# SSD chunk scan: the output is computed channel-major without transposes, the causal mask moves from the decay to the C·B product, and the cross-chunk term joins the same accumulation

A Trainium2 kernel in Tile, reviewed for correctness before it was run.

## The reference

~~~python
import math
import jax, jax.numpy as jnp
from jax import lax
import numpy as np
D_MODEL = 1024
BATCH = 1
SEQ = 256
DEPTH = 2
N_MIXERS = 2
N_MLA = (DEPTH + 1) // 2
N_SSD = DEPTH // 2
N_SUB = 3
EPS = 1e-6
D_FF = 2816
MLA_HEADS = 16
Q_LORA = 384
KV_LORA = 256
QK_NOPE = 64
QK_ROPE = 32
QK_HEAD = QK_NOPE + QK_ROPE
V_HEAD = 64
MLA_A_DIM = Q_LORA + KV_LORA + QK_ROPE
ROPE_THETA = 10000.0
Q_BLOCK = 128
MAX_POS_OFFSET = 1024
SSD_EXPAND = 2
D_INNER = SSD_EXPAND * D_MODEL
SSD_HEAD_DIM = 64
SSD_HEADS = D_INNER // SSD_HEAD_DIM
SSD_GROUPS = 4
SSD_STATE = 128
CONV_WIDTH = 4
CHUNK = 128
CONV_DIM = D_INNER + 2 * SSD_GROUPS * SSD_STATE
IN_PROJ_DIM = 2 * D_INNER + 2 * SSD_GROUPS * SSD_STATE + SSD_HEADS
DT_MIN = 0.001
DT_MAX = 0.1
kernel_name = 'hybrid_mla_ssd_macaron_adaln'
def rms_norm(x, gain):
    xf = x.astype(jnp.float32)
    y = xf * lax.rsqrt(jnp.mean(xf * xf, axis=-1, keepdims=True) + EPS)
    return (y * gain.astype(jnp.float32)).astype(x.dtype)
def modulate(x, gain, mod):
    return rms_norm(x, gain) * (1 + mod[:, None, 1]) + mod[:, None, 0]
def swiglu(h, w_gu, w_down):
    g, u = jnp.split(h @ w_gu, 2, axis=-1)
    return (jax.nn.silu(g) * u) @ w_down
def rope_tables(positions):
    inv = 1.0 / (ROPE_THETA ** (jnp.arange(0, QK_ROPE, 2, dtype=jnp.float32) / QK_ROPE))
    ang = positions.astype(jnp.float32)[..., None] * inv
    return jnp.cos(ang), jnp.sin(ang)
def apply_rope(x, cos, sin):
    x1, x2 = jnp.split(x, 2, axis=-1)
    cos = cos[:, :, None].astype(x.dtype)
    sin = sin[:, :, None].astype(x.dtype)
    return jnp.concatenate([x1 * cos - x2 * sin, x1 * sin + x2 * cos], axis=-1)
def causal_block_attention(q, k, v):
    Bn, S, H, Dh = q.shape
    Dv = v.shape[-1]
    nb = S // Q_BLOCK
    scale = Dh ** -0.5
    qb = q.reshape(Bn, nb, Q_BLOCK, H, Dh).transpose(1, 0, 3, 2, 4)
    kt = k.transpose(0, 2, 1, 3)
    vt = v.transpose(0, 2, 1, 3)
    k_pos = jnp.arange(S)
    def one_block(args):
        q_blk, i = args
        s = jnp.einsum('bhqd,bhkd->bhqk', q_blk, kt, preferred_element_type=jnp.float32) * scale
        q_pos = i * Q_BLOCK + jnp.arange(Q_BLOCK)
        s = jnp.where(k_pos[None, :] <= q_pos[:, None], s, -jnp.inf)
        p = jax.nn.softmax(s, axis=-1).astype(vt.dtype)
        return jnp.einsum('bhqk,bhkd->bhqd', p, vt)
    o = lax.map(one_block, (qb, jnp.arange(nb)))
    return o.transpose(1, 0, 3, 2, 4).reshape(Bn, S, H, Dv)
def mla_mixer(h, cos, sin, w_a, q_a_gain, kv_a_gain, w_qb, w_kvb, q_gain, k_gain, w_o):
    Bn, S, _ = h.shape
    q_lat, kv_lat, k_rope = jnp.split(h @ w_a, [Q_LORA, Q_LORA + KV_LORA], axis=-1)
    q = (rms_norm(q_lat, q_a_gain) @ w_qb).reshape(Bn, S, MLA_HEADS, QK_HEAD)
    kv = (rms_norm(kv_lat, kv_a_gain) @ w_kvb).reshape(Bn, S, MLA_HEADS, QK_NOPE + V_HEAD)
    k_nope, v = jnp.split(kv, [QK_NOPE], axis=-1)
    k_rope = jnp.broadcast_to(k_rope[:, :, None, :], (Bn, S, MLA_HEADS, QK_ROPE))
    k = jnp.concatenate([k_nope, k_rope], axis=-1)
    q = rms_norm(q, q_gain)
    k = rms_norm(k, k_gain)
    q = jnp.concatenate([q[..., :QK_NOPE], apply_rope(q[..., QK_NOPE:], cos, sin)], axis=-1)
    k = jnp.concatenate([k[..., :QK_NOPE], apply_rope(k[..., QK_NOPE:], cos, sin)], axis=-1)
    o = causal_block_attention(q, k, v)
    return o.reshape(Bn, S, MLA_HEADS * V_HEAD) @ w_o
def causal_depthwise_conv(u, w, b):
    out = lax.conv_general_dilated(
        u, w[:, None, :].astype(u.dtype), window_strides=(1,), padding=[(CONV_WIDTH - 1, 0)],
        dimension_numbers=('NWC', 'WIO', 'NWC'), feature_group_count=u.shape[-1])
    return out + b
def ssd_chunked_scan(x, dt, A, Bm, Cm):
    Bn, S, H, P = x.shape
    G, N = Bm.shape[2], Bm.shape[3]
    K = H // G
    nc = S // CHUNK
    f32 = jnp.float32
    xdt = (x.astype(f32) * dt[..., None]).reshape(Bn, nc, CHUNK, G, K, P)
    a = (dt * A).reshape(Bn, nc, CHUNK, G, K).transpose(0, 1, 3, 4, 2)
    Bc = Bm.astype(f32).reshape(Bn, nc, CHUNK, G, N)
    Cc = Cm.astype(f32).reshape(Bn, nc, CHUNK, G, N)
    a_cum = jnp.cumsum(a, axis=-1)
    seg = a_cum[..., :, None] - a_cum[..., None, :]
    causal = jnp.tril(jnp.ones((CHUNK, CHUNK), dtype=bool))
    decay_ls = jnp.exp(jnp.where(causal, seg, -jnp.inf))
    cb = jnp.einsum('bclgn,bcsgn->bcgls', Cc, Bc)
    y_diag = jnp.einsum('bcgls,bcgkls,bcsgkp->bclgkp', cb, decay_ls, xdt)
    decay_to_end = jnp.exp(a_cum[..., -1:] - a_cum)
    states = jnp.einsum('bclgn,bcgkl,bclgkp->bcgkpn', Bc, decay_to_end, xdt)
    chunk_decay = jnp.exp(a_cum[..., -1])
    def step(carry, inp):
        st, dec = inp
        return carry * dec[..., None, None] + st, carry
    init = jnp.zeros((Bn, G, K, P, N), f32)
    _, prev = lax.scan(step, init, (states.transpose(1, 0, 2, 3, 4, 5), chunk_decay.transpose(1, 0, 2, 3)))
    prev = prev.transpose(1, 0, 2, 3, 4, 5)
    y_off = jnp.einsum('bclgn,bcgkpn,bcgkl->bclgkp', Cc, prev, jnp.exp(a_cum))
    return (y_diag + y_off).reshape(Bn, S, H, P).astype(x.dtype)
def ssd_mixer(h, w_in, conv_w, conv_b, dt_bias, a_log, d_skip, norm_gain, w_out):
    Bn, S, _ = h.shape
    z, xbc, dt = jnp.split(h @ w_in, [D_INNER, D_INNER + CONV_DIM], axis=-1)
    xbc = jax.nn.silu(causal_depthwise_conv(xbc, conv_w, conv_b))
    xs, Bm, Cm = jnp.split(xbc, [D_INNER, D_INNER + SSD_GROUPS * SSD_STATE], axis=-1)
    xs = xs.reshape(Bn, S, SSD_HEADS, SSD_HEAD_DIM)
    Bm = Bm.reshape(Bn, S, SSD_GROUPS, SSD_STATE)
    Cm = Cm.reshape(Bn, S, SSD_GROUPS, SSD_STATE)
    dt = jax.nn.softplus(dt.astype(jnp.float32) + dt_bias.astype(jnp.float32))
    A = -jnp.exp(a_log.astype(jnp.float32))
    y = ssd_chunked_scan(xs, dt, A, Bm, Cm)
    y = (y + d_skip[:, None] * xs).reshape(Bn, S, D_INNER)
    g = (y * jax.nn.silu(z)).reshape(Bn, S, SSD_GROUPS, D_INNER // SSD_GROUPS)
    g = rms_norm(g, norm_gain.reshape(SSD_GROUPS, D_INNER // SSD_GROUPS)).reshape(Bn, S, D_INNER)
    return g @ w_out
def setup_inputs(seed: int = 0) -> dict:
    key = jax.random.key(seed)
    ks = jax.random.split(key, 32)
    f32 = jnp.float32
    def nrm(k, shape, fan_in, mult=1.0):
        return jax.random.normal(k, shape, f32) * (mult * fan_in ** -0.5)
    def gain(k, shape):
        return 1.0 + 0.02 * jax.random.normal(k, shape, f32)
    x = jax.random.normal(ks[0], (BATCH, SEQ, D_MODEL), f32)
    c = jax.random.normal(ks[1], (BATCH, D_MODEL), f32)
    positions = (jax.random.randint(ks[2], (BATCH, 1), 0, MAX_POS_OFFSET, dtype=jnp.int32)
                 + jnp.arange(SEQ, dtype=jnp.int32)[None, :])
    norm_gain = gain(ks[3], (DEPTH, N_SUB, D_MODEL))
    ada_w = nrm(ks[4], (DEPTH, D_MODEL, N_SUB * 3 * D_MODEL), D_MODEL, 0.5)
    ada_b = 0.02 * jax.random.normal(ks[5], (DEPTH, N_SUB * 3 * D_MODEL), f32)
    ffn_w_gu = nrm(ks[6], (DEPTH, 2, D_MODEL, 2 * D_FF), D_MODEL)
    ffn_w_down = nrm(ks[7], (DEPTH, 2, D_FF, D_MODEL), D_FF)
    mla_w_a = nrm(ks[8], (N_MLA, D_MODEL, MLA_A_DIM), D_MODEL)
    mla_q_a_gain = gain(ks[9], (N_MLA, Q_LORA))
    mla_kv_a_gain = gain(ks[10], (N_MLA, KV_LORA))
    mla_w_qb = nrm(ks[11], (N_MLA, Q_LORA, MLA_HEADS * QK_HEAD), Q_LORA)
    mla_w_kvb = nrm(ks[12], (N_MLA, KV_LORA, MLA_HEADS * (QK_NOPE + V_HEAD)), KV_LORA)
    mla_q_gain = gain(ks[13], (N_MLA, QK_HEAD))
    mla_k_gain = gain(ks[14], (N_MLA, QK_HEAD))
    mla_w_o = nrm(ks[15], (N_MLA, MLA_HEADS * V_HEAD, D_MODEL), MLA_HEADS * V_HEAD)
    ssd_w_in = nrm(ks[16], (N_SSD, D_MODEL, IN_PROJ_DIM), D_MODEL)
    ssd_conv_w = nrm(ks[17], (N_SSD, CONV_WIDTH, CONV_DIM), CONV_WIDTH)
    ssd_conv_b = 0.02 * jax.random.normal(ks[18], (N_SSD, CONV_DIM), f32)
    dt0 = jnp.exp(jax.random.uniform(ks[19], (N_SSD, SSD_HEADS), f32, math.log(DT_MIN), math.log(DT_MAX)))
    ssd_dt_bias = dt0 + jnp.log(-jnp.expm1(-dt0))
    ssd_a_log = jnp.log(jax.random.uniform(ks[20], (N_SSD, SSD_HEADS), f32, 1.0, 16.0))
    ssd_d = gain(ks[21], (N_SSD, SSD_HEADS))
    ssd_norm_gain = gain(ks[22], (N_SSD, D_INNER))
    ssd_w_out = nrm(ks[23], (N_SSD, D_INNER, D_MODEL), D_INNER)
    return {
        'x': x, 'c': c, 'positions': positions,
        'norm_gain': norm_gain, 'ada_w': ada_w, 'ada_b': ada_b,
        'ffn_w_gu': ffn_w_gu, 'ffn_w_down': ffn_w_down,
        'mla_w_a': mla_w_a, 'mla_q_a_gain': mla_q_a_gain, 'mla_kv_a_gain': mla_kv_a_gain,
        'mla_w_qb': mla_w_qb, 'mla_w_kvb': mla_w_kvb, 'mla_q_gain': mla_q_gain,
        'mla_k_gain': mla_k_gain, 'mla_w_o': mla_w_o,
        'ssd_w_in': ssd_w_in, 'ssd_conv_w': ssd_conv_w, 'ssd_conv_b': ssd_conv_b,
        'ssd_dt_bias': ssd_dt_bias, 'ssd_a_log': ssd_a_log, 'ssd_d': ssd_d,
        'ssd_norm_gain': ssd_norm_gain, 'ssd_w_out': ssd_w_out,
    }
def reference(x, c, positions, norm_gain, ada_w, ada_b, ffn_w_gu, ffn_w_down,
              mla_w_a, mla_q_a_gain, mla_kv_a_gain, mla_w_qb, mla_w_kvb, mla_q_gain,
              mla_k_gain, mla_w_o, ssd_w_in, ssd_conv_w, ssd_conv_b, ssd_dt_bias,
              ssd_a_log, ssd_d, ssd_norm_gain, ssd_w_out):
    Bn = x.shape[0]
    cos, sin = rope_tables(positions)
    mods = jnp.einsum('bd,lde->lbe', jax.nn.silu(c), ada_w) + ada_b[:, None, :]
    mods = mods.reshape(DEPTH, Bn, N_SUB, 3, D_MODEL)
    for i in range(DEPTH):
        m = mods[i]
        j = i // N_MIXERS
        h = modulate(x, norm_gain[i, 0], m[:, 0])
        x = x + 0.5 * m[:, None, 0, 2] * swiglu(h, ffn_w_gu[i, 0], ffn_w_down[i, 0])
        h = modulate(x, norm_gain[i, 1], m[:, 1])
        if i % N_MIXERS == 0:
            y = mla_mixer(h, cos, sin, mla_w_a[j], mla_q_a_gain[j], mla_kv_a_gain[j], mla_w_qb[j],
                          mla_w_kvb[j], mla_q_gain[j], mla_k_gain[j], mla_w_o[j])
        else:
            y = ssd_mixer(h, ssd_w_in[j], ssd_conv_w[j], ssd_conv_b[j], ssd_dt_bias[j], ssd_a_log[j],
                          ssd_d[j], ssd_norm_gain[j], ssd_w_out[j])
        x = x + m[:, None, 1, 2] * y
        h = modulate(x, norm_gain[i, 2], m[:, 2])
        x = x + 0.5 * m[:, None, 2, 2] * swiglu(h, ffn_w_gu[i, 1], ffn_w_down[i, 1])
    return x
_drawn_inputs = setup_inputs
def setup_inputs(seed=0):
    import zlib
    import numpy as np
    out = dict(_drawn_inputs(seed))
    spreads = {}
    factors = {'norm_gain': 5.158,
     'mla_q_a_gain': 8.0,
     'mla_kv_a_gain': 8.0,
     'mla_q_gain': 8.0,
     'mla_k_gain': 8.0,
     'ssd_conv_b': 33.437,
     'ssd_d': 64.0,
     'ssd_norm_gain': 55.3}
    for name, (base, spread) in spreads.items():
        noise = np.random.default_rng([zlib.crc32(name.encode()), seed]).standard_normal(out[name].shape)
        drawn = base * np.exp(spread * noise) if base else spread * noise
        out[name] = __import__('jax').numpy.asarray(drawn.astype(out[name].dtype))
    for name, factor in factors.items():
        out[name] = (out[name] * factor).astype(out[name].dtype)
    return out
~~~

## The kernel before

This version passed the check below.

Parts that the change does not touch are left out, as marked.

~~~python
from contextlib import ExitStack
import concourse.bass as bass
import concourse.tile as tile
from concourse import mybir
from concourse.masks import make_identity
F32 = mybir.dt.float32
F32R = mybir.dt.float32r
BF16 = mybir.dt.bfloat16
I32 = mybir.dt.int32
AF = mybir.ActivationFunctionType
ALU = mybir.AluOpType
AX = mybir.AxisListType
D = 1024
T = 256
NK = D // 128
DFF = 2816
NJ = DFF // 128
NX = T + 2
EPS = 1e-6
HEADS = 16
SSD_HEADS = 32
RAW_COLS = 2048
RAW_BUFS = 5
W_BUFS = 5
AHEAD = 2
NSLOT = 35
NDEF = 6
ZRAW = 13
SETUP_AT = 15
ADA_AT = (20, 4, 16, 20, 0)
BIG_NEG = -1e30
SSD_ORDER = "ccccczzcz" + "ccczccczz" + "ccczcccz" * 2 + "zzzzzz"
SSD_STEPS = (1, 1)
SSD_EARLY = 5
SSD_EVERY = 4
SSD_HOOKS = 13
MLA_EVERY = 2
PROBS_ACT = (1,)
SDEF = 5
DT_AT = 6
OPENING = (("a", 0), ("a", 1), ("w", 0), ("w", 1), ("a", 2), ("w", 2), ("w", 3), ("a", 3))
CONSTS = (("adab", 144), ("ng", 48), ("latg", 5), ("qkg_col", 2), ("qkg_row", 64), ("inv", 16), ("convw", 96),
# ... lines 43 to 53 left out
class Trunk:
    def __init__(self, ctx, tc, a, out):
        self.tc, self.nc, self.a, self.out = tc, tc.nc, a, out
        self.p = ctx.enter_context(tc.tile_pool(name="sb", bufs=1))
        self.ps_pool = ctx.enter_context(
            tc.tile_pool(name="ps", bufs=8, space=bass.MemoryType.PSUM))
# ... lines 60 to 64 left out
    def bank(self):
        return self.ps_pool.tile([128, 512], F32, name=self.name("bank"), tag="bank", bufs=8)
    def slot(self, dt=F32, cols=512):
        return self.p.tile([128, cols], dt, name=self.name("sl"), tag="sl", bufs=NSLOT)
    def t1(self):
        return self.p.tile([128, T], F32, name=self.name("t1"), tag="t1", bufs=8)
    def t3(self, cols=384):
        return self.p.tile([128, cols], F32, name=self.name("t3"), tag="t3", bufs=10)
    def small(self, shape, tag, bufs=2, dt=F32):
        return self.p.tile(shape, dt, name=self.name(tag), tag=tag, bufs=bufs)
    def const(self, shape, nm, dt=F32):
        return self.p.tile(shape, dt, name=nm, tag=nm, bufs=1)
# ... lines 77 to 138 left out
    def prefetch(self, upto=RAW_BUFS):
        while self.next_load < len(self.seq) and self.live < upto:
# ... lines 141 to 143 left out
            raw = self.p.tile([128, RAW_COLS], F32, name=self.name("raw"), tag="raw", bufs=RAW_BUFS)
# ... lines 145 to 164 left out
    def split_next(self, in_slots=False):
# ... lines 166 to 176 left out
        else:
            hi = self.p.tile([128, D], F32R, name=self.name("whi"), tag="whi", bufs=W_BUFS)
            lo = self.p.tile([128, D], F32R, name=self.name("wlo"), tag="wlo", bufs=W_BUFS)
# ... lines 180 to 236 left out
    def mm3(self, out, sta, mov, start, stop):
# ... lines 238 to 240 left out
        mm(out, sta[1], mov[0], start=False, stop=stop)
    def proj(self, ps, w, X, M=128, ks=range(NK), first=True, last=True):
        n = X[0][0].shape[-1]
        for k in ks:
# ... lines 245 to 303 left out
    def table(self, name):
        self.order(self.nc.scalar.preload_act_table_set(name))
    def order(self, ins):
        self.tc.keep_in_program_order(ins)
    def sumsq(self, m):
# ... lines 309 to 329 left out
    def norm_chunks(self, s, R, ms):
# ... lines 331 to 338 left out
        return [self.split_act(t) for t in ts]
    def rstd_cols(self, sqs, n, late=False):
        nc = self.nc
        ps = self.bank()
# ... lines 343 to 360 left out
    def spread_row(self, r):
        ps = self.spread(r)
        R = self.small([128, T], "R", 1)
# ... lines 364 to 425 left out
    def ffn(self, s):
        H = []
# ... lines 428 to 435 left out
        else:
            X = self.Xn
# ... lines 438 to 441 left out
        for j in range(j0, NJ):
            if s == 0 and j == SETUP_AT:
                self.mla_setup()
            if s and j == NDEF:
                X = X2
# ... lines 447 to 463 left out
    def open_first(self):
# ... lines 465 to 472 left out
        R = self.spread_row(self.rstd_cols(sqs, D, late=True))
# ... lines 474 to 480 left out
        for n, (kind, u) in enumerate(OPENING):
            if kind == "a":
# ... lines 483 to 489 left out
                for m in (2 * u, 2 * u + 1):
                    self.order(nc.scalar.activation(out=xn[m], in_=xn[m], func=AF.Identity,
                                                    scale=self.scol[0][:, m:m + 1], bias=self.mod[:, 0, m:m + 1]))
                X += [self.split_act(xn[m]) for m in (2 * u, 2 * u + 1)]
                new = [(t, range(2 * u, 2 * u + 2)) for t in range(len(tiles))]
# ... lines 495 to 505 left out
    def mla_setup(self):
# ... lines 507 to 511 left out
        self.gcol = self.const([128, 1], "gcol")
        self.order(nc.vector.tensor_tensor(out=self.gcol, in0=colg[:, 0:1], in1=colg[:, 1:2], op=ALU.mult))
        pos = self.const([128, 2], "pos")
        self.order(nc.vector.tensor_copy(out=pos, in_=self.posi))
        ang = self.const([128, 2, 16], "ang")
        nc.vector.tensor_tensor(out=ang, in0=pos.rearrange("p (c o) -> p c o", o=1).broadcast_to([128, 2, 16]),
                                in1=inv.rearrange("p (o d) -> p o d", o=1).broadcast_to([128, 2, 16]), op=ALU.mult)
        kk = self.const([128, 2, 16], "angk")
        magic = 12582912.0
# ... lines 521 to 524 left out
        pi = 3.1415925
        nc.vector.tensor_scalar(out=ang, in0=ang, scalar1=pi, scalar2=-pi, op0=ALU.min, op1=ALU.max)
        sin = self.const([128, 2, 16], "sin")
        cos = self.const([128, 2, 16], "cos")
# ... lines 529 to 533 left out
        for i in range(2):
            t1 = self.const([128, 2, 32], f"ropec{i}")
            t2 = self.const([128, 2, 32], f"ropes{i}")
            g1 = rowg[:, i:i + 1, 0:16].broadcast_to([128, 2, 16])
            g2 = rowg[:, i:i + 1, 16:32].broadcast_to([128, 2, 16])
            nc.vector.tensor_tensor(out=t1[:, :, 0:16], in0=cos, in1=g1, op=ALU.mult)
            nc.vector.tensor_tensor(out=t1[:, :, 16:32], in0=cos, in1=g2, op=ALU.mult)
            nc.vector.scalar_tensor_tensor(out=t2[:, :, 0:16], in0=sin, scalar=-1.0, in1=g2, op0=ALU.mult, op1=ALU.mult)
            nc.vector.tensor_tensor(out=t2[:, :, 16:32], in0=sin, in1=g1, op=ALU.mult)
            self.rt.append((t1, t2))
        self.identb = self.const([128, 128], "identb", BF16)
        self.order(nc.vector.tensor_copy(out=self.identb, in_=self.ident))
        m0 = self.t1()[:, 0:128]
        self.order(nc.gpsimd.memset(m0, 0.0))
        nc.gpsimd.affine_select(out=m0, in_=m0, pattern=[[-1, 128]], compare_op=ALU.is_ge, fill=BIG_NEG, base=0,
                                channel_multiplier=1)
        self.maskq = self.const([128, 128], "maskq", BF16)
        nc.vector.tensor_copy(out=self.maskq, in_=m0)
    def rope(self, out, in_, tab, n):
        nc = self.nc
        t1, t2 = tab
        a, b = [self.small([128, 128], "rope", 4)[:, 0:n * 32].rearrange("p (h d) -> p h d", d=32) for _ in range(2)]
        nc.vector.tensor_tensor(out=a, in0=in_, in1=t1, op=ALU.mult)
        nc.vector.tensor_tensor(out=b[:, :, 0:16], in0=in_[:, :, 16:32], in1=t2[:, :, 0:16], op=ALU.mult)
        nc.vector.tensor_tensor(out=b[:, :, 16:32], in0=in_[:, :, 0:16], in1=t2[:, :, 16:32], op=ALU.mult)
        nc.vector.tensor_tensor(out=out, in0=a, in1=b, op=ALU.add)
    def rsqrt(self, v):
# ... lines 561 to 563 left out
        nc.scalar.activation(out=y, in_=v, func=AF.Ln)
        nc.scalar.activation(out=y, in_=y, func=AF.Exp, scale=-0.5)
        nc.vector.tensor_tensor(out=t, in0=y, in1=y, op=ALU.mult)
        nc.vector.tensor_tensor(out=t, in0=t, in1=v, op=ALU.mult)
# ... lines 568 to 570 left out
    def latent(self, ps, R, g):
        nc = self.nc
        bc = self.bias_col(ps)
        tk = self.t1()
        nc.vector.tensor_tensor(out=tk, in0=ps[:, 0:T], in1=R, op=ALU.mult)
        sq = self.t3(T)
        nc.scalar.activation(out=sq, in_=tk, func=AF.Square, bias=bc)
        nc.vector.tensor_scalar(out=tk, in0=tk, scalar1=bc, scalar2=self.qag[:, g:g + 1], op0=ALU.add, op1=ALU.mult)
        return self.split_act(tk), sq
    def tok_proj(self, n, c, lats, ws):
        ps = self.bank()
        t = slice(c * 128, (c + 1) * 128)
        for k, ((lh, ll), w) in enumerate(zip(lats, ws)):
            self.mm3(ps[:, 0:n], (lh[:, t], ll[:, t]), w, start=(k == 0), stop=(k == len(lats) - 1))
        return ps
    def heads_t(self, src):
        ps = self.bank()
        for i in range(2):
            for c in range(2):
                o = i * 256 + c * 128
                self.transpose(out=ps[0:96, o:o + 128], in_=src[c][i], identity=self.ident)
        return ps
    def heads_evac(self, ps, gain):
        t = self.slot()
        if gain is None:
            self.nc.scalar.copy(out=t[0:96, :], in_=ps[0:96, :])
        else:
            self.nc.scalar.activation(out=t[0:96, :], in_=ps[0:96, :], func=AF.Copy, scale=gain)
        return t
    def mla(self, s):
# ... lines 601 to 603 left out
        X = self.Xn
        def c2(t, n):
            return t.rearrange("p (c o) -> p c o", o=1).broadcast_to([128, 2, n])
        def h4(t, d):
            return t.rearrange("p (h o) -> p h o", o=1).broadcast_to([128, t.shape[-1], d])
        kvp = self.proj_first(X, [128, 128])
        r = self.rstd_cols([self.ssum], D)
        rp = self.bank()
        self.proj(rp, self.piece(), X, 32)
        R = self.spread_row(r)
# ... lines 614 to 617 left out
        self.proj(qp[1], self.piece(), X)
        kr = self.t1()
        nc.vector.tensor_tensor(out=kr[0:32], in0=rp[0:32, 0:T], in1=R[0:32], op=ALU.mult)
        nc.vector.tensor_scalar(out=kr[0:32], in0=kr[0:32], scalar1=rp[0:32, T:T + 1], scalar2=None, op0=ALU.add)
# ... lines 622 to 626 left out
        for c in range(2):
            self.transpose(out=krp[:, c * 32:(c + 1) * 32], in_=kr[0:32, c * 128:(c + 1) * 128],
                                identity=self.ident[0:32, 0:32])
        q.append(self.latent(qp[1], R, 3))
        kvl = [z for z, _ in kv]
# ... lines 632 to 636 left out
        krt = self.small([128, 2, 32], "krt", 1)
        nc.scalar.copy(out=krt, in_=krp[:, 0:64].rearrange("p (c d) -> p c d", d=32))
        sr = self.small([128, 2], "sr", 1)
        junk = self.small([128, 32], "junk", 1)
# ... lines 641 to 649 left out
        S = self.small([128, 2, 16], "kS", 1)
        RK, A1 = [None, None], [None, None]
        def k_sq(half):
            for c in range(2):
                sq = self.slot()
                nc.scalar.activation(out=sq, in_=kp[half][c], func=AF.Square)
                nc.vector.reduce_sum(out=S[:, c, half * 8:(half + 1) * 8], in_=sq.rearrange("p (h d) -> p h d", d=64),
# ... lines 657 to 665 left out
        def k_tok(quad):
            half, i2 = divmod(quad, 2)
            hs = slice(i2 * 4, i2 * 4 + 4)
            KK = []
            for c in range(2):
                kk = self.t3().rearrange("p (h d) -> p h d", d=96)
                nc.vector.tensor_tensor(out=kk[:, :, 0:64],
                                        in0=kp[half][c].rearrange("p (h d) -> p h d", d=64)[:, hs],
                                        in1=h4(A1[half][:, c, hs], 64), op=ALU.mult)
                nc.vector.tensor_tensor(out=kk[:, :, 64:96], in0=rr[:, c:c + 1, :].broadcast_to([128, 4, 32]),
                                        in1=h4(RK[half][:, c, hs], 32), op=ALU.mult)
                KK.append(kk)
# ... lines 678 to 680 left out
        KT, QT, V = [], {}, [[None, None], [None, None]]
# ... lines 682 to 684 left out
        def v_evac(half, vp):
            for c in range(2):
                V[c][half] = self.slot()
                nc.scalar.activation(out=V[c][half], in_=vp[c], func=AF.Copy, scale=rkv[:, c:c + 1])
        ql = [z for z, _ in q]
# ... lines 690 to 695 left out
        def q_evac(quad, c, ps):
# ... lines 697 to 699 left out
            pv = ps[:, 0:384].rearrange("p (h d) -> p h d", d=96)
            sq = self.t3()
            nc.scalar.activation(out=sq, in_=ps[:, 0:384], func=AF.Square)
            qq = self.t3().rearrange("p (h d) -> p h d", d=96)
            nc.scalar.copy(out=qq[:, :, 0:64], in_=pv[:, :, 0:64])
            self.rope(qq[:, :, 64:96], pv[:, :, 64:96],
                      [t[:, c:c + 1, :].broadcast_to([128, 4, 32]) for t in self.rt[0]], 4)
            nc.vector.reduce_sum(out=SSQ[quad][:, c, :], in_=sq.rearrange("p (h d) -> p h d", d=96), axis=AX.X)
            QQ[quad].append(qq)
# ... lines 709 to 732 left out
        p1 = q_proj(0, 1)
        b0 = quad_t(kk0)
        q_evac(0, 0, p0)
        kk2 = k_tok(2)
        p0 = q_proj(1, 0)
        kt_evac(b0)
        b1 = quad_t(kk1)
        q_evac(0, 1, p1)
# ... lines 741 to 752 left out
        def scores(h):
# ... lines 754 to 757 left out
            ps = SC[h] = self.bank()
            self.matmul(ps[:, 0:256], qt[:, 128:256], kt, start=True, stop=False)
            self.matmul(ps[:, 128:256], self.identb, self.maskq, start=False, stop=True)
            self.matmul(ps[:, 256:384], qt[:, 0:128], kt[:, 0:128], start=True, stop=False)
            self.matmul(ps[:, 256:384], self.identb, self.maskq, start=False, stop=True)
        def softmax(h):
            quad, hh = divmod(h, 4)
# ... lines 765 to 772 left out
            P = self.t3()
            for c, sl in ((1, slice(0, 256)), (0, slice(256, 384))):
                nc.scalar.activation(out=P[:, sl], in_=ps[:, sl], func=AF.Exp, bias=mx[:, c:c + 1],
                                     scale=cq[:, c, hh:hh + 1], accum_out=DEN[quad][:, c, hh:hh + 1])
            SC[h] = P
        def probs_t(h):
            P = SC.pop(h)
            pp = PB[h] = self.bank()
            for b in range(3):
                self.transpose(out=pp[:, b * 128:(b + 1) * 128], in_=P[:, b * 128:(b + 1) * 128],
                                    identity=self.ident)
        def probs_evac(h):
            PTs[h] = self.t3()
            if h % 4 in PROBS_ACT:
                nc.scalar.copy(out=PTs[h], in_=PB.pop(h)[:, 0:384])
            else:
                nc.vector.tensor_copy(out=PTs[h], in_=PB.pop(h)[:, 0:384])
        def values(h):
# ... lines 791 to 794 left out
            PT = PTs.pop(h)
            hc = slice(h8 * 64, (h8 + 1) * 64)
            o0 = O[quad][:, hh * 64:(hh + 1) * 64]
            o1 = O[quad][:, 256 + hh * 64:256 + (hh + 1) * 64]
            self.matmul(o1, PT[:, 0:128], V[0][half][:, hc], start=True, stop=False)
            self.matmul(o1, PT[:, 128:256], V[1][half][:, hc], start=False, stop=True)
            self.matmul(o0, PT[:, 256:384], V[0][half][:, hc], start=True, stop=True)
        def o_evac(quad):
            den = DEN.pop(quad)
            nc.vector.reciprocal(out=den, in_=den)
            t = ON[quad] = self.slot()
            nc.vector.tensor_tensor(
                out=t.rearrange("p (c h d) -> p c h d", c=2, d=64),
                in0=O.pop(quad).rearrange("p (c h d) -> p c h d", c=2, d=64),
                in1=den.rearrange("p c (h o) -> p c h o", o=1).broadcast_to([128, 2, 4, 64]), op=ALU.mult)
        def o_t(quad):
            t = ON.pop(quad)
            ps = OB[quad] = self.bank()
            for b in range(2):
                for c in range(2):
                    self.transpose(out=ps[:, b * 256 + c * 128:b * 256 + (c + 1) * 128],
                                        in_=t[:, c * 256 + b * 128:c * 256 + (b + 1) * 128], identity=self.ident)
        def o_split(quad):
            ps = OB.pop(quad)
            hi, lo = self.slot(F32R), self.slot(F32R)
            self.split_pair(hi, lo, ps)
            for b in range(2):
# ... lines 822 to 842 left out
                if hh == 1:
                    q_evac(nq, 0, turn.p0)
                    turn.p1 = q_proj(nq, 1)
                if hh == 2:
                    q_evac(nq, 1, turn.p1)
                if hh == 3:
                    q_rstd(nq)
            if 0 <= t - 2 < HEADS:
                probs_t(t - 2)
            if 0 <= t - 4 < HEADS:
                values(t - 4)
            if t >= 9 and t % 4 == 1:
                o_t(t // 4 - 2)
            if quad + 1 < 4:
                if hh == 1:
                    turn.qb = quad_t(QQ[quad + 1])
                if hh == 2:
                    QT[quad + 1] = [self.heads_evac(b, None) for b in turn.qb]
            if t % 2 == 1:
                self.ada_half()
        tail = HEADS + 3
        for t in range(tail):
            turn(t)
        rest = [lambda t=t: turn(t) for t in range(tail, HEADS + 7)]
        self.down(s, 8, lambda k: OT[k], rest, 2, 2, 1, MLA_EVERY)
    def ssd_setup(self):
        nc = self.nc
        self.cw, self.cbias, self.dsk, self.sng, self.dtb = [
            self.cst[n] for n in ("convw", "convb", "dskip", "ssdg", "dtb")]
        self.nega = self.const([128, 32], "s_nega")
        self.order(nc.scalar.activation(out=self.nega, in_=self.cst["alog"], func=AF.Exp))
        nc.vector.tensor_scalar(out=self.nega, in0=self.nega, scalar1=-1.0, scalar2=None, op0=ALU.mult)
        u = self.t1()[:, 0:128]
        self.order(nc.gpsimd.affine_select(out=u, in_=self.ones, pattern=[[1, 128]], compare_op=ALU.is_ge, fill=0.0, base=0,
                                channel_multiplier=-1))
        self.tri = self.const([128, 128], "s_trir", F32R)
        nc.vector.tensor_copy(out=self.tri, in_=u)
        self.onesr = self.const([128, 128], "s_onesr", F32R)
        self.order(nc.vector.tensor_copy(out=self.onesr, in_=self.ones))
        m0 = self.t1()[:, 0:128]
        self.order(nc.gpsimd.memset(m0, 0.0))
        nc.gpsimd.affine_select(out=m0, in_=m0, pattern=[[1, 128]], compare_op=ALU.is_ge, fill=BIG_NEG, base=0,
                                channel_multiplier=-1)
        self.maskl = self.const([128, 128], "maskl", BF16)
        nc.vector.tensor_copy(out=self.maskl, in_=m0)
        self.pick = self.const([128, 32], "s_pick", F32R)
        nc.gpsimd.memset(self.pick[64:128].bitcast(F32), 0.0)
        self.acr = self.const([128, T], "acr", F32R)
        nc.gpsimd.memset(self.acr[64:128].bitcast(F32), 0.0)
        self.order(nc.vector.tensor_tensor(out=self.pick[0:64], in0=self.ident[0:64, 0:32], in1=self.ident[0:64, 32:64], op=ALU.add))
    def conv_evac(self, ps, R, j, dst):
        nc = self.nc
        u = self.t3(T + 3)
        nc.gpsimd.memset(u[:, 0:3], 0.0)
        if R is None:
            nc.scalar.copy(out=u[:, 3:], in_=ps[:, 0:T])
        else:
            bc = self.bias_col(ps)
            nc.vector.tensor_tensor(out=u[:, 3:], in0=ps[:, 0:T], in1=R, op=ALU.mult)
            nc.scalar.activation(out=u[:, 3:], in_=u[:, 3:], func=AF.Identity, bias=bc)
        cw = self.cw[:, 4 * j:4 * j + 4]
        nc.scalar.activation(out=dst, in_=u[:, 3:], func=AF.Identity, scale=cw[:, 3:4], bias=self.cbias[:, j:j + 1])
        for t in range(2, -1, -1):
            nc.vector.scalar_tensor_tensor(out=dst, in0=u[:, t:t + T], scalar=cw[:, t:t + 1], in1=dst,
                                           op0=ALU.mult, op1=ALU.add)
    def ssd_dt(self, ps, R):
        nc = self.nc
        uf = self.t1()
        nc.vector.tensor_tensor(out=uf[0:32], in0=ps[0:32, 0:T], in1=R[0:32], op=ALU.mult)
        nc.vector.tensor_scalar(out=uf[0:32], in0=uf[0:32], scalar1=ps[0:32, T:T + 1], scalar2=self.dtb[0:32],
                                op0=ALU.add, op1=ALU.add)
        yield
        yield
        yield
        pt = self.bank()
        for c in range(2):
            self.transpose(out=pt[:, c * 32:(c + 1) * 32], in_=uf[0:32, c * 128:(c + 1) * 128],
                                identity=self.ident[0:32, 0:32])
        yield
        w = self.const([128, 8, 64], "dtw")
        u, e, z, z2, z4, p, d, g = [w[:, i, :] for i in range(8)]
        nc.vector.tensor_copy(out=u, in_=pt[:, 0:64])
        nc.vector.scalar_tensor_tensor(out=e, in0=u, scalar=-1.0, in1=u, op0=ALU.mult, op1=ALU.max)
        self.order(nc.scalar.activation(out=e, in_=e, func=AF.Exp, scale=-1.0))
        yield
        nc.vector.tensor_scalar(out=z, in0=e, scalar1=2.0, scalar2=None, op0=ALU.add)
# ... lines 929 to 938 left out
            nc.vector.tensor_tensor(out=p, in0=p, in1=z4 if n > 1 else z2, op=ALU.mult)
            if n > 1:
                nc.vector.tensor_scalar(out=g, in0=z2, scalar1=a, scalar2=b, op0=ALU.mult, op1=ALU.add)
                nc.vector.tensor_tensor(out=p, in0=p, in1=g, op=ALU.add)
            else:
                nc.vector.tensor_scalar(out=p, in0=p, scalar1=1.0, scalar2=None, op0=ALU.add)
        yield
        nc.vector.scalar_tensor_tensor(out=p, in0=p, scalar=2.0, in1=z, op0=ALU.mult, op1=ALU.mult)
        nc.vector.scalar_tensor_tensor(out=d, in0=u, scalar=0.0, in1=p, op0=ALU.max, op1=ALU.add)
        self.dt = d.rearrange("p (c h) -> p c h", c=2)
        av = self.const([128, 2, 2, 32], "a_f")
        nc.vector.tensor_tensor(
            out=av, in0=self.dt.rearrange("p c (o h) -> p c o h", o=1).broadcast_to([128, 2, 2, 32]),
            in1=self.nega.rearrange("p (c o h) -> p c o h", c=1, o=1).broadcast_to([128, 2, 2, 32]), op=ALU.mult)
        yield
        ah = self.const([128, 2, 2, 32], "a_h", F32R)
        al = self.const([128, 2, 2, 32], "a_l", F32R)
        nc.vector.tensor_copy(out=ah, in_=av)
        nc.vector.tensor_tensor(out=al, in0=av, in1=ah.bitcast(F32), op=ALU.subtract)
        yield
        yield
        yield
        pc = self.bank()
        for c in range(2):
            o = pc[:, c * 32:(c + 1) * 32]
            self.matmul(o, self.tri, ah[:, c, 0], start=True, stop=False)
            self.matmul(o, self.tri, al[:, c, 0], start=False, stop=True)
        o = pc[:, 64:96]
        self.matmul(o, self.onesr, ah[:, 0, 0], start=True, stop=False)
        self.matmul(o, self.onesr, al[:, 0, 0], start=False, stop=True)
        pr = self.bank()
        for c in range(2):
            o = pr[0:64, c * 128:(c + 1) * 128]
            self.matmul(o, ah[:, c].rearrange("p o h -> p (o h)"), self.tri, start=True, stop=False)
            self.matmul(o, al[:, c].rearrange("p o h -> p (o h)"), self.tri, start=False, stop=True)
        yield
        self.nac = self.const([128, 2, 32], "nac")
        nc.vector.tensor_scalar(out=self.nac, in0=pc[:, 0:64].rearrange("p (c h) -> p c h", c=2), scalar1=-1.0,
                                scalar2=None, op0=ALU.mult)
        self.ein = self.const([128, 32], "ein")
        self.order(nc.scalar.activation(out=self.ein, in_=pc[:, 32:64], func=AF.Exp))
        self.dte = self.const([128, 32], "dte")
        nc.vector.tensor_tensor(out=self.dte, in0=pc[:, 64:96], in1=self.nac[:, 0], op=ALU.add)
        self.order(nc.scalar.activation(out=self.dte, in_=self.dte, func=AF.Exp))
        nc.vector.tensor_copy(out=self.acr[0:64], in_=pr[0:64, 0:T])
        nc.vector.tensor_tensor(out=self.acr[32:64], in0=pr[32:64, 0:T], in1=self.acr[32:64].bitcast(F32),
                                op=ALU.subtract)
    def ssd_group(self, g, BT, CT, xsT):
        nc = self.nc
        def hcol(t, n):
            return t[:, 8 * g:8 * g + 8].rearrange("p (h o) -> p h o", o=1).broadcast_to([128, 8, n])
        def heads(t):
            return t.rearrange("p (h d) -> p h d", d=64)
        def xs_tok(c):
            ps = self.bank()
            for j in range(4):
                self.transpose(out=ps[:, j * 128:(j + 1) * 128], in_=xsT[j][:, c * 128:(c + 1) * 128],
                                    identity=self.ident)
            return ps
        def xs_dt(c, ps):
            t = self.slot()
            nc.vector.tensor_tensor(out=heads(t), in0=heads(ps), in1=hcol(self.dt[:, c], 64), op=ALU.mult)
            return t
        def decay(i):
            ps = self.bank()
            for j in range(2):
                h = 8 * g + 2 * i + j
                self.matmul(ps[:, j * T:(j + 1) * T], self.pick[:, h:h + 1].broadcast_to([128, 128]),
                                 self.acr, start=(j == 0), stop=False)
            self.matmul(ps.rearrange("p (j l) -> p j l", j=4), self.identb,
                             self.maskl.rearrange("p (o l) -> p o l", o=1).broadcast_to([128, 4, 128]),
                             start=False, stop=True)
            return ps
        def decay_exp(i, ps):
            t = self.slot()
            for j in range(2):
                h = 8 * g + 2 * i + j
                for c in range(2):
                    o = slice(j * T + c * 128, j * T + (c + 1) * 128)
                    self.order(nc.scalar.activation(out=t[:, o], in_=ps[:, o], func=AF.Exp,
                                                    bias=self.nac[:, c, h:h + 1]))
            return t
        def times_cb(t):
            tv = t.rearrange("p (h c l) -> p h c l", h=2, c=2)
            nc.vector.tensor_tensor(out=tv, in0=tv, in1=bc[:, 0:2, :].rearrange("p (o c) l -> p o c l", o=1)
                                    .broadcast_to([128, 2, 2, 128]), op=ALU.mult)
        def ymm(i, t):
            for j in range(2):
                hc = slice((2 * i + j) * 64, (2 * i + j + 1) * 64)
                for c in range(2):
                    self.matmul(yp[c][:, hc], t[:, j * T + c * 128:j * T + (c + 1) * 128], xdt[c][:, hc],
                                     start=True, stop=True)
        yield
        cbp = self.bank()
        self.matmul(cbp[:, 0:T], BT[:, 0:128], CT[:, 0:T], start=True, stop=True)
        self.matmul(cbp[:, T:T + 128], BT[:, 128:256], CT[:, 128:256], start=True, stop=True)
        x0 = xs_tok(0)
        yield
        bc = self.t3().rearrange("p (c l) -> p c l", c=3)
        nc.scalar.copy(out=bc[:, 0], in_=cbp[:, 0:128])
        nc.scalar.copy(out=bc[:, 2:0:-1], in_=cbp[:, 128:384].rearrange("p (c l) -> p c l", c=2))
        xdt = [xs_dt(0, x0)]
        x1 = xs_tok(1)
        d0 = decay(0)
        yield
        m0 = decay_exp(0, d0)
        xdt.append(xs_dt(1, x1))
        d1 = decay(1)
        yield
        m1 = decay_exp(1, d1)
        times_cb(m0)
        xe = self.slot()
        nc.vector.tensor_tensor(out=heads(xe), in0=heads(xdt[0]), in1=hcol(self.dte, 64), op=ALU.mult)
        d2 = decay(2)
        yield
        m2 = decay_exp(2, d2)
        times_cb(m1)
        yp = [self.bank(), self.bank()]
        ymm(0, m0)
        off = self.bank()
        self.matmul(off, bc[:, 2, :], xe, start=True, stop=True)
        yield
        times_cb(m2)
        ymm(1, m1)
        d3 = decay(3)
        yield
        m3 = decay_exp(3, d3)
        ymm(2, m2)
        yt = [self.slot(), self.slot()]
        nc.vector.tensor_tensor(out=heads(yt[1]), in0=heads(off), in1=hcol(self.ein, 64), op=ALU.mult)
        yield
        times_cb(m3)
        yield
        ymm(3, m3)
        yield
        nc.scalar.copy(out=yt[0], in_=yp[0])
        nc.vector.tensor_tensor(out=yt[1], in0=yt[1], in1=yp[1], op=ALU.add)
        yield
        tp = []
        for j in range(2):
            ps = self.bank()
            tp.append(ps)
            for jj in range(2):
                for c in range(2):
                    self.transpose(out=ps[:, jj * T + c * 128:jj * T + (c + 1) * 128],
                                        in_=yt[c][:, (2 * j + jj) * 128:(2 * j + jj + 1) * 128], identity=self.ident)
        yield
        for j in range(4):
            ch = 4 * g + j
            nc.vector.scalar_tensor_tensor(out=xsT[j], in0=xsT[j], scalar=self.dsk[:, ch:ch + 1],
                                           in1=tp[j // 2][:, (j % 2) * T:(j % 2 + 1) * T], op0=ALU.mult, op1=ALU.add)
            if j == 1:
                yield
    def ssd(self, s):
        nc = self.nc
        X, X2 = self.Xn, []
        scans, gates = [], []
        done = dict(conv=0, scan=-1, z=0, gate=0)
        def step(n=1):
            self.pin = True
            for _ in range(n):
                for line in (scans, gates):
                    if line is gates and done["gate"] >= done["scan"]:
                        continue
                    while line:
                        try:
                            next(line[0])
                            break
                        except StopIteration:
                            line.pop(0)
                            done["scan" if line is scans else "gate"] += 1
                            if line is gates:
                                break
            self.pin = False
        pend, raws, xs_all, Z, G = [], [], [], [], []
        dst = []
        dtp, ps = self.proj_first(X, [32, 128])
        r = self.rstd_cols([self.ssum], D)
        R = None
        pair = {}
        def evac(kind, i, ps, deferred, direct=False):
            if i % 2 == 0:
                pair[kind] = self.slot()
            c0 = (i % 2) * T
            v = pair[kind][:, c0:c0 + T]
            open_pair = [t for t in raws if t[0] is pair[kind]]
            if open_pair:
                open_pair[0][2] = c0 + T
            elif not direct:
                raws.append([pair[kind], c0, c0 + T])
            if kind == "c":
                g, q = divmod(i, 6)
# ... lines 1131 to 1135 left out
        def flush():
            for t, c0, c1 in raws:
                self.order(nc.scalar.activation(out=t[:, c0:c1], in_=t[:, c0:c1], func=AF.Silu))
            raws.clear()
            done["z"] = len(Z)
# ... lines 1141 to 1145 left out
        def gate(g):
            sqs = []
            for ch in range(4 * g, 4 * g + 4):
                y = xs_all[ch]
                nc.vector.tensor_tensor(out=y, in0=y, in1=Z[ch], op=ALU.mult)
            yield
            for i in range(4):
                sq = self.t1()
                nc.scalar.activation(out=sq, in_=xs_all[4 * g + i], func=AF.Square)
                sqs.append(sq)
            add = nc.vector if g == 3 else nc.gpsimd
            for i in range(3):
                add.tensor_tensor(out=sqs[0], in0=sqs[0], in1=sqs[i + 1], op=ALU.add)
# ... lines 1159 to 1165 left out
            for i in range(4):
                ch = 4 * g + i
                y = xs_all[ch]
                nc.vector.scalar_tensor_tensor(out=y, in0=y, scalar=self.sng[:, ch:ch + 1], in1=ps[:, 0:T],
                                               op0=ALU.mult, op1=ALU.mult)
                if i == 1:
                    yield
            for i in range(4):
                G.append(self.split_act(xs_all[4 * g + i]))
                if i == 1:
                    yield
        order, c, z = [], 0, 0
        for kind in SSD_ORDER:
            order.append((kind, c if kind == "c" else z))
            c, z = c + (kind == "c"), z + (kind == "z")
        for n, (kind, i) in enumerate(order):
# ... lines 1182 to 1185 left out
            if n == 1:
                R = self.spread_row(r)
# ... lines 1188 to 1194 left out
            if n == SDEF - 1:
                X = X2
# ... lines 1197 to 1230 left out
def lay_out(i):
# ... lines 1232 to 1236 left out
    def rows(v):
        return np.broadcast_to(v, (128, v.shape[0]))
    def tiles(w, M=128):
        k, n = w.shape
# ... lines 1241 to 1268 left out
    for g in range(4):
        conv += [B[:, g * 128:(g + 1) * 128], C[:, g * 128:(g + 1) * 128]]
        conv += [xs[:, ch * 128:(ch + 1) * 128] for ch in range(4 * g, 4 * g + 4)]
    gates = [z[:, ch * 128:(ch + 1) * 128] for ch in range(16)]
    parts += [tiles((conv if kind == "c" else gates).pop(0)) for kind in SSD_ORDER]
    o["win"] = np.concatenate(parts, axis=1)
# ... lines 1275 to 1284 left out
def kernel(**inputs):
    import numpy as np
    import concourse.bacc as bacc
    from concourse.bass_utils import run_bass_kernel_spmd
    nc = bacc.Bacc("TRN2", target_bir_lowering=False, num_devices=1)
    arrays, aps = {}, {}
    for name, v in lay_out(inputs).items():
        arrays[f"in_{name}_dram"] = v
        aps[name] = nc.dram_tensor(f"in_{name}_dram", v.shape, mybir.dt.from_np(v.dtype), kind="ExternalInput").ap()
    out = nc.dram_tensor("out_0_dram", (128, NK * T), F32, kind="ExternalOutput").ap()
# ... lines 1295 to 1300 left out
~~~

## The change

The rewrite makes each SSD group cheaper. It swaps the matmul operands so that `ymm` produces the output with channels on partitions, which removes the eight output transposes and the separate off-diagonal path through `xe`, `ein` and `dte`. Each head gets one three-block decay tile (chunk 0 on itself, chunk 0 into chunk 1, chunk 1 on itself), with the cross-chunk decay folded into the bias `ate`. The mask matmul is replaced by zeroing the lower triangle (l < s) of blocks 0 and 2 of `bc` once per group, and `times_cb` clamps the decay at 1 while multiplying it by `bc`.

~~~diff
--- before.py
+++ after.py
@@ -878,14 +878,8 @@
         self.tri = self.const([128, 128], "s_trir", F32R)
         nc.vector.tensor_copy(out=self.tri, in_=u)
         self.onesr = self.const([128, 128], "s_onesr", F32R)
         self.order(nc.vector.tensor_copy(out=self.onesr, in_=self.ones))
-        m0 = self.t1()[:, 0:128]
-        self.order(nc.gpsimd.memset(m0, 0.0))
-        nc.gpsimd.affine_select(out=m0, in_=m0, pattern=[[1, 128]], compare_op=ALU.is_ge, fill=BIG_NEG, base=0,
-                                channel_multiplier=-1)
-        self.maskl = self.const([128, 128], "maskl", BF16)
-        nc.vector.tensor_copy(out=self.maskl, in_=m0)
         self.pick = self.const([128, 32], "s_pick", F32R)
         nc.gpsimd.memset(self.pick[64:128].bitcast(F32), 0.0)
         self.acr = self.const([128, T], "acr", F32R)
         nc.gpsimd.memset(self.acr[64:128].bitcast(F32), 0.0)
@@ -974,13 +968,10 @@
         yield
         self.nac = self.const([128, 2, 32], "nac")
         nc.vector.tensor_scalar(out=self.nac, in0=pc[:, 0:64].rearrange("p (c h) -> p c h", c=2), scalar1=-1.0,
                                 scalar2=None, op0=ALU.mult)
-        self.ein = self.const([128, 32], "ein")
-        self.order(nc.scalar.activation(out=self.ein, in_=pc[:, 32:64], func=AF.Exp))
-        self.dte = self.const([128, 32], "dte")
-        nc.vector.tensor_tensor(out=self.dte, in0=pc[:, 64:96], in1=self.nac[:, 0], op=ALU.add)
-        self.order(nc.scalar.activation(out=self.dte, in_=self.dte, func=AF.Exp))
+        self.ate = self.const([128, 32], "ate")
+        nc.vector.tensor_tensor(out=self.ate, in0=pc[:, 64:96], in1=self.nac[:, 0], op=ALU.add)
         nc.vector.tensor_copy(out=self.acr[0:64], in_=pr[0:64, 0:T])
         nc.vector.tensor_tensor(out=self.acr[32:64], in0=pr[32:64, 0:T], in1=self.acr[32:64].bitcast(F32),
                                 op=ALU.subtract)
     def ssd_group(self, g, BT, CT, xsT):
@@ -1003,93 +994,79 @@
             ps = self.bank()
             for j in range(2):
                 h = 8 * g + 2 * i + j
                 self.matmul(ps[:, j * T:(j + 1) * T], self.pick[:, h:h + 1].broadcast_to([128, 128]),
-                                 self.acr, start=(j == 0), stop=False)
-            self.matmul(ps.rearrange("p (j l) -> p j l", j=4), self.identb,
-                             self.maskl.rearrange("p (o l) -> p o l", o=1).broadcast_to([128, 4, 128]),
-                             start=False, stop=True)
+                                 self.acr, start=(j == 0), stop=(j == 1))
             return ps
         def decay_exp(i, ps):
-            t = self.slot()
+            ts = []
             for j in range(2):
                 h = 8 * g + 2 * i + j
-                for c in range(2):
-                    o = slice(j * T + c * 128, j * T + (c + 1) * 128)
-                    self.order(nc.scalar.activation(out=t[:, o], in_=ps[:, o], func=AF.Exp,
-                                                    bias=self.nac[:, c, h:h + 1]))
-            return t
-        def times_cb(t):
-            tv = t.rearrange("p (h c l) -> p h c l", h=2, c=2)
-            nc.vector.tensor_tensor(out=tv, in0=tv, in1=bc[:, 0:2, :].rearrange("p (o c) l -> p o c l", o=1)
-                                    .broadcast_to([128, 2, 2, 128]), op=ALU.mult)
-        def ymm(i, t):
-            for j in range(2):
-                hc = slice((2 * i + j) * 64, (2 * i + j + 1) * 64)
-                for c in range(2):
-                    self.matmul(yp[c][:, hc], t[:, j * T + c * 128:j * T + (c + 1) * 128], xdt[c][:, hc],
-                                     start=True, stop=True)
+                t = self.t3()
+                for b, (l, bias) in enumerate(((0, self.nac[:, 0, h:h + 1]), (1, self.ate[:, h:h + 1]),
+                                               (1, self.nac[:, 1, h:h + 1]))):
+                    o = j * T + l * 128
+                    self.order(nc.scalar.activation(out=t[:, b * 128:(b + 1) * 128], in_=ps[:, o:o + 128],
+                                                    func=AF.Exp, bias=bias))
+                ts.append(t)
+            return ts
+        def times_cb(ts):
+            for t in ts:
+                nc.vector.scalar_tensor_tensor(out=t, in0=t, scalar=1.0, in1=bc, op0=ALU.min, op1=ALU.mult)
+        def ymm(i, ts):
+            ps = self.bank()
+            for c, (l0, b0) in enumerate(((0, 0), (128, 256))):
+                for j in range(2):
+                    hc = slice((2 * i + j) * 64, (2 * i + j + 1) * 64)
+                    self.matmul(ps[j * 64:(j + 1) * 64, l0:T], xdt[c][:, hc], ts[j][:, b0:b0 + T - l0],
+                                     start=(c == 0), stop=(c == 1))
+            return ps
+        def leave(i, ps):
+            ch = 4 * g + i
+            nc.vector.scalar_tensor_tensor(out=xsT[i], in0=xsT[i], scalar=self.dsk[:, ch:ch + 1],
+                                           in1=ps[:, 0:T], op0=ALU.mult, op1=ALU.add)
         yield
         cbp = self.bank()
         self.matmul(cbp[:, 0:T], BT[:, 0:128], CT[:, 0:T], start=True, stop=True)
         self.matmul(cbp[:, T:T + 128], BT[:, 128:256], CT[:, 128:256], start=True, stop=True)
         x0 = xs_tok(0)
         yield
-        bc = self.t3().rearrange("p (c l) -> p c l", c=3)
-        nc.scalar.copy(out=bc[:, 0], in_=cbp[:, 0:128])
-        nc.scalar.copy(out=bc[:, 2:0:-1], in_=cbp[:, 128:384].rearrange("p (c l) -> p c l", c=2))
+        bc = self.t3()
+        nc.scalar.copy(out=bc, in_=cbp[:, 0:384])
+        for b in (0, 2):
+            nc.gpsimd.affine_select(out=bc[:, b * 128:(b + 1) * 128], in_=bc[:, b * 128:(b + 1) * 128],
+                                    pattern=[[1, 128]], compare_op=ALU.is_ge, fill=0.0, base=0, channel_multiplier=-1)
         xdt = [xs_dt(0, x0)]
         x1 = xs_tok(1)
         d0 = decay(0)
         yield
         m0 = decay_exp(0, d0)
         xdt.append(xs_dt(1, x1))
         d1 = decay(1)
         yield
+        times_cb(m0)
         m1 = decay_exp(1, d1)
-        times_cb(m0)
-        xe = self.slot()
-        nc.vector.tensor_tensor(out=heads(xe), in0=heads(xdt[0]), in1=hcol(self.dte, 64), op=ALU.mult)
         d2 = decay(2)
         yield
+        times_cb(m1)
         m2 = decay_exp(2, d2)
-        times_cb(m1)
-        yp = [self.bank(), self.bank()]
-        ymm(0, m0)
-        off = self.bank()
-        self.matmul(off, bc[:, 2, :], xe, start=True, stop=True)
+        y0 = ymm(0, m0)
         yield
         times_cb(m2)
-        ymm(1, m1)
+        y1 = ymm(1, m1)
         d3 = decay(3)
+        leave(0, y0)
         yield
         m3 = decay_exp(3, d3)
-        ymm(2, m2)
-        yt = [self.slot(), self.slot()]
-        nc.vector.tensor_tensor(out=heads(yt[1]), in0=heads(off), in1=hcol(self.ein, 64), op=ALU.mult)
+        y2 = ymm(2, m2)
+        leave(1, y1)
         yield
         times_cb(m3)
-        yield
-        ymm(3, m3)
-        yield
-        nc.scalar.copy(out=yt[0], in_=yp[0])
-        nc.vector.tensor_tensor(out=yt[1], in0=yt[1], in1=yp[1], op=ALU.add)
-        yield
-        tp = []
-        for j in range(2):
-            ps = self.bank()
-            tp.append(ps)
-            for jj in range(2):
-                for c in range(2):
-                    self.transpose(out=ps[:, jj * T + c * 128:jj * T + (c + 1) * 128],
-                                        in_=yt[c][:, (2 * j + jj) * 128:(2 * j + jj + 1) * 128], identity=self.ident)
-        yield
-        for j in range(4):
-            ch = 4 * g + j
-            nc.vector.scalar_tensor_tensor(out=xsT[j], in0=xsT[j], scalar=self.dsk[:, ch:ch + 1],
-                                           in1=tp[j // 2][:, (j % 2) * T:(j % 2 + 1) * T], op0=ALU.mult, op1=ALU.add)
-            if j == 1:
-                yield
+        leave(2, y2)
+        yield
+        y3 = ymm(3, m3)
+        yield
+        leave(3, y3)
     def ssd(self, s):
         nc = self.nc
         X, X2 = self.Xn, []
         scans, gates = [], []
~~~

## The check

The check is the build for the chip, then a run in the instruction-level simulator with its race detector on. The run must end, and the outputs must be finite and agree with the reference within bounds. The ways it can end:

A. it passes
B. a data race: two accesses to the same memory (SBUF, PSUM or DRAM) that nothing orders, a PSUM bank conflict among them
C. a semaphore race: a wait that different increments can meet, or an increment or clear that is not ordered with a wait and can change what the wait sees
D. deadlock or hang: instructions wait on each other for ever, whether the build finds the cycle, the simulator stops, or the run times out
E. NaN or inf turns up in an output or on the way
F. wrong values: finite, but they differ from the reference by more than the check allows
G. a read of memory that was never written or still holds another tile's data, or an access out of bounds
H. the build refuses the kernel: no space, an operand or instruction that the hardware rules do not allow, or a check of the builder such as low-precision accumulation
I. the chip stops the program with an error

## The review, before the run

**Block layout.** `cbp` holds (s0, l0..255) in columns 0:256 and (s1, l1) in 256:384, and `bc` copies it straight. `decay_exp` writes blocks (l0, `nac[:,0]`), (l1, `ate`) and (l1, `nac[:,1]`). `ymm` uses columns 0:256 with `xdt[0]` and 256:384 with `xdt[1]` into `ps[..., 128:256]`. These agree. `ate` is the chunk-0 total minus the chunk-0 cumulative sum, so block 1 is exp(acum1[l] + tot0 − acum0[s]), the state-passing term.

**Heads and channels.** Output partitions `j*64` hold head 8g+2i+j. That matches channel tile 4g+i, `dsk[:, ch]` and `xsT[i]`.

**Mask.** `affine_select` keeps l − p ≥ 0 on blocks 0 and 2, the same predicate as the old `maskl`. Block 1 is fully causal and stays unmasked.

**PSUM flags.** In `decay`, j=0 starts and clears the bank, and j=1 then overwrites its own columns. In `ymm`, j=0 covers quadrants 0–1 and j=1 covers quadrants 2–3. The Trainium skill's PSUM page makes the zero region bank × quadrants written, so the second start does not clear the first head's bits. The c=1 matmuls then add on columns 128:256. `scores` already starts on 0:256 and stops on only part of it. An output starting at partition 64 is a legal column tile.

**Banks.** At most three are live in a group (`y0`, `y1`, `d3`), fewer than before.

**t3 slots.** The peak is `bc` + m0 + m1 + m2 = 7, plus a short-lived `u` from `conv_evac`, against 10. By m3, m0 and m1 have had their last reader emitted. `down` is not shown, so a small doubt remains.

**In-place hazards.** `leave` overwrites `xsT[i]` after both `xs_tok` calls have been emitted, and tile tracking orders it. `ate` and `nac` are written in `ssd_dt`, which runs ahead of the scans. There are fewer yields, and the gates stay held behind `done["scan"]`.

**Least trusted: the unmasked exponential.** Before, −1e30 reached PSUM ahead of `AF.Exp`, so every argument was ≤ 0 up to rounding. Now blocks 0 and 2 evaluate exp(acum[l] − acum[s]) for l < s too, where the argument is positive.

- `norm_gain` is scaled by 5.158 and 1+mod is about 1 ± 0.3, so h has rms near 5.4 and raw dt has a standard deviation near 5.4.
- `dt_bias` runs from −6.9 to −2.25. Mean softplus is therefore about 0.25 to 1.2 per token, typically 0.6.
- A runs from −1 to −16. Over 128 tokens the exponent reaches about 0.6 · 8.5 · 128 ≈ 650 for a typical head, and above 1000 for the largest.
- fp32 exp overflows at about 88.7, so most heads write +inf into `t` in the lower-left corner (l small, s large).

The author's guard is `op0=ALU.min` with 1.0 in `times_cb`. It yields min(inf, 1) · 0 = 0, so arithmetically the final output should be finite and right. However, it acts one instruction after the `activation` has already stored inf in SBUF. If the simulator demands finite results from each instruction, it stops at the first group's `decay_exp(0, d0)`. Clamping the argument before the Exp, or keeping the additive mask, would avoid this.

If intermediate infinities are tolerated, nothing else found here breaks the result. Legitimate decays are ≤ 1 up to rounding, so the clamp costs no accuracy.

Chances: A 33%, B 2%, C 1%, D 4%, E 51%, F 4%, G 1%, H 3%, I 1%.

Forecast: E

## The result

The version produced NaN or inf.

~~~text
NonfiniteError: dt.float32@bank_1471_9449_set:[[512, 128], [1, 128]]_acted has 4095 nonfinite elements, 24.993896484375%
~~~

## The repair

A later version passed the same check. Against the failing version:

~~~diff
--- before.py
+++ after.py
@@ -17,19 +17,19 @@
 NJ = DFF // 128
 NX = T + 2
 EPS = 1e-6
 HEADS = 16
 SSD_HEADS = 32
 RAW_COLS = 2048
 RAW_BUFS = 5
 W_BUFS = 5
 AHEAD = 2
-NSLOT = 35
+NSLOT = 32
 NDEF = 6
 ZRAW = 13
 SETUP_AT = 15
 ADA_AT = (20, 4, 16, 20, 0)
 BIG_NEG = -1e30
 SSD_ORDER = "ccccczzcz" + "ccczccczz" + "ccczcccz" * 2 + "zzzzzz"
 SSD_STEPS = (1, 1)
 SSD_EARLY = 5
 SSD_EVERY = 4
@@ -992,38 +992,40 @@
             return t
         def decay(i):
             ps = self.bank()
             for j in range(2):
                 h = 8 * g + 2 * i + j
                 self.matmul(ps[:, j * T:(j + 1) * T], self.pick[:, h:h + 1].broadcast_to([128, 128]),
                                  self.acr, start=(j == 0), stop=(j == 1))
             return ps
         def decay_exp(i, ps):
-            ts = []
+            t = self.p.tile([128, 2, 3, 128], F32, name=self.name("dec"), tag="dec", bufs=3)
             for j in range(2):
                 h = 8 * g + 2 * i + j
-                t = self.t3()
-                for b, (l, bias) in enumerate(((0, self.nac[:, 0, h:h + 1]), (1, self.ate[:, h:h + 1]),
-                                               (1, self.nac[:, 1, h:h + 1]))):
-                    o = j * T + l * 128
-                    self.order(nc.scalar.activation(out=t[:, b * 128:(b + 1) * 128], in_=ps[:, o:o + 128],
-                                                    func=AF.Exp, bias=bias))
-                ts.append(t)
-            return ts
-        def times_cb(ts):
-            for t in ts:
-                nc.vector.scalar_tensor_tensor(out=t, in0=t, scalar=1.0, in1=bc, op0=ALU.min, op1=ALU.mult)
-        def ymm(i, ts):
+                o = j * T + 128
+                self.order(nc.scalar.activation(out=t[:, j, 1], in_=ps[:, o:o + 128], func=AF.Exp,
+                                                bias=self.ate[:, h:h + 1]))
+                for c in range(2):
+                    o = j * T + c * 128
+                    nc.vector.tensor_scalar(out=t[:, j, 2 * c], in0=ps[:, o:o + 128], scalar1=self.nac[:, c, h:h + 1],
+                                            scalar2=0.0, op0=ALU.add, op1=ALU.min)
+            self.order(nc.scalar.activation(out=t[:, :, 0:3:2], in_=t[:, :, 0:3:2], func=AF.Exp))
+            return t
+        def times_cb(t):
+            nc.vector.tensor_tensor(out=t, in0=t, in1=bc.rearrange("p (o c l) -> p o c l", o=1, c=3)
+                                    .broadcast_to([128, 2, 3, 128]), op=ALU.mult)
+        def ymm(i, t):
             ps = self.bank()
-            for c, (l0, b0) in enumerate(((0, 0), (128, 256))):
+            for c in range(2):
                 for j in range(2):
                     hc = slice((2 * i + j) * 64, (2 * i + j + 1) * 64)
-                    self.matmul(ps[j * 64:(j + 1) * 64, l0:T], xdt[c][:, hc], ts[j][:, b0:b0 + T - l0],
+                    self.matmul(ps[j * 64:(j + 1) * 64, c * 128:T], xdt[c][:, hc],
+                                     t[:, j, 2 * c:2 + c],
                                      start=(c == 0), stop=(c == 1))
             return ps
         def leave(i, ps):
             ch = 4 * g + i
             nc.vector.scalar_tensor_tensor(out=xsT[i], in0=xsT[i], scalar=self.dsk[:, ch:ch + 1],
                                            in1=ps[:, 0:T], op0=ALU.mult, op1=ALU.add)
         yield
         cbp = self.bank()
         self.matmul(cbp[:, 0:T], BT[:, 0:128], CT[:, 0:T], start=True, stop=True)
~~~

## Which parts matter

Each of these was run through the same check:

- only the part of the repair at lines 26 to 26 (from `NSLOT = 35`) of the failing version: produced NaN or inf, as before
- only the part of the repair at lines 1001 to 1020 (from `ts = []`) of the failing version: was refused by the build ("ValueError: Not enough space for pool "sb" with 213.5625 kb per partition, max_allocated=0 in MemoryType.SB. There was 207.8740234375 kb per partition left /   Pool allocated at kernel.py:57 /   line 1274, in kernel: with tile.TileContext(nc) as tc, ExitStack() as ctx:")

## Why

The old `decay` added `self.maskl` (BIG_NEG where l < s) into the PSUM bank with a matmul. Every argument of the later Exp was therefore at most about 0, or about −1e30. The change deletes that matmul and zeroes the wrong-side triangle of `bc` instead. `decay_exp` now runs `func=AF.Exp, bias=bias` straight on the bank.

With s on the partition and l on the column, block 0 computes exp(acum0[l] − acum0[s]), and block 2 does the same for chunk 1. The cumulative sums fall with position because `nega` is negative. For l ≥ s the argument is ≤ 0. For l < s it is positive and grows with s − l. An fp32 exp overflows above about 88.7. Block 1 is safe, since `ate` is the chunk total minus the cumulative sum and its argument is ≤ 0.

The guard, `op0=ALU.min` with 1.0 in `times_cb`, comes in a later instruction. It can only act on an infinity that the activation has already produced.

The message fits. `[[512, 128], [1, 128]]` is a 128 × 128 read of a 512-column bank, and `_acted` reads as the activated value of that operand. 4095 of 16384 is the printed 24.9939%. A block has 8128 elements with l < s, so about half of that triangle overflowed. 4095 is also 90 · 91 / 2, the number of pairs with s − l ≥ 38. If that is the set, the cumulative sum falls by about 2.3 per token. The match is suggestive, not proof.

The shape alone would also fit the 128-column Exp in `softmax`. That code is unchanged from a passing version, so it is not the place.

**What cures it.** In the repaired `decay_exp`, blocks 0 and 2 first go through `scalar2=0.0, op0=ALU.add, op1=ALU.min` on the vector engine. Exp runs on the clamped result, so it cannot overflow. Entries with l < s become exp(0) = 1, and the zeros in `bc` remove them. Entries with l ≥ s are unchanged apart from rounding. This is a cure: the infinity is never made. It also makes the later min needless, so `times_cb` becomes a plain multiply.

**What does not.** `NSLOT = 32` alone gave NaN or inf as before. It only makes room. The `dec` tag takes 3 × 3072 bytes, and without the cut the build refused the pool at 213.5625 kb against 207.874 kb. Three slots of 2080 bytes free 6.09375 kb, which gives 207.46875 kb. The `[128, 2, 3, 128]` tile, the single strided Exp over both heads and the re-indexed `ymm` are layout: `t[:, j, 2 * c:2 + c]` names the same blocks as before.

The runs show that the whole repair passes and that the slot cut alone does not help. The `decay_exp` part was never run on its own, because the build refused it. A smaller repair would keep the `t3` tiles, write the clamped sum into blocks 0 and 2, and run Exp there in place without bias. It would need no new tag (not run).

The message does not settle which group, head or chunk failed, nor whether the values were inf rather than NaN. The arithmetic points to +inf.

## On a chip

Probably only the checker objects: if the Exp gives +inf or any large finite value there, `min` with 1.0 and the zero in `bc` turn it into 0 before the matmul reads it. This rests on the code. No page states what ScalarE returns for a finite overflowing argument or how the vector engine's min treats inf, and no chip run is shown.

## The review in hindsight

The review was right in both cause and letter. The deciding step was to ask what the deleted mask had protected: "Now blocks 0 and 2 evaluate exp(acum[l] − acum[s]) for l < s too, where the argument is positive." It then put numbers on dt and A, giving exponents in the hundreds against a limit of 88.7. It also saw that the clamp "acts one instruction after the `activation` has already stored inf in SBUF".

The 33% left on A was the open question of whether intermediate infinities are tolerated, and the run answered it. Of its two proposed repairs, clamping before the Exp is what the passing version does, and the additive mask is what the earlier passing version did.

Its guess that the stop comes at "the first group's `decay_exp(0, d0)`" is neither confirmed nor refuted by the message.

## What to carry to other kernels

When a causal mask moves from before an exponential to after it, work out the argument on the masked side with the real input scales; decays over a chunk can reach hundreds, far past the fp32 limit near 88.7. A `min` after the Exp, ahead of the zero multiply, may repair the final value (a zero multiply alone would not: inf times 0 is NaN), but the infinity already exists and a check of each result stops there. Clamp the argument before the Exp, where every unmasked argument is at most the clamp, and still zero the masked entries afterwards, since a clamp at 0 leaves 1 there. If the clamp needs a new tile tag, recount the pool, since here that part without the slot cut was refused for space.
